# A change to a kernel

A Trainium2 kernel in Tile. Each change is traced through the code before it is run; then its result is given, and at the end why.

## The inputs

From the reference program:

~~~python
D_MODEL = 2048
BATCH = 1
SEQ = 256
DEPTH = 1
PLE_DIM = 256
MIX_WIDTH = D_MODEL
N_HEADS = 8
QK_NOPE_DIM = 128
QK_ROPE_DIM = 64
V_HEAD_DIM = 128
QK_HEAD_DIM = QK_NOPE_DIM + QK_ROPE_DIM
Q_LORA = 512
KV_LORA = 256
ATTN_WIDTH = N_HEADS * V_HEAD_DIM
ROPE_THETA = 10000.0
Q_BLOCK = 128
SSM_WIDTH = MIX_WIDTH - ATTN_WIDTH
SSM_GROUP = 16
SSM_GROUPS = SSM_WIDTH // SSM_GROUP
SSM_STATE = 64
DT_MIN = 1e-3
DT_MAX = 1e-1
N_IN = Q_LORA + KV_LORA + QK_ROPE_DIM + SSM_WIDTH
D_FF = int(math.ceil((8 * D_MODEL / 3) / 256) * 256)
EPS = 1e-6
kernel_name = "hybrid_mla_s5_parallel_heads"
_first_inputs = setup_inputs
_narrow_inputs = setup_inputs
~~~

The reference program's inputs, by name, type and shape:

~~~text
x: float32 [1, 256, 2048]
p: float32 [1, 1, 256, 256]
positions: int32 [1, 256]
g_mix_norm: float32 [1, 2048]
w_in: float32 [1, 2048, 1856]
g_q_lora: float32 [1, 512]
w_uq: float32 [1, 512, 1536]
g_kv_lora: float32 [1, 256]
w_ukv: float32 [1, 256, 2048]
g_q_head: float32 [1, 192]
g_k_head: float32 [1, 192]
lam_re: float32 [1, 64, 64]
lam_im: float32 [1, 64, 64]
log_dt: float32 [1, 64]
b_re: float32 [1, 64, 64, 16]
b_im: float32 [1, 64, 64, 16]
c_re: float32 [1, 64, 16, 64]
c_im: float32 [1, 64, 16, 64]
d_skip: float32 [1, 64, 16]
w_glu: float32 [1, 1024, 1024]
b_glu: float32 [1, 1024]
g_out_attn: float32 [1, 1024]
g_out_ssm: float32 [1, 1024]
w_o: float32 [1, 2048, 2048]
g_ffn_norm: float32 [1, 2048]
w_gate: float32 [1, 2048, 5632]
w_up: float32 [1, 2048, 5632]
w_down: float32 [1, 5632, 2048]
g_ple_norm: float32 [1, 2048]
w_ple_gate: float32 [1, 2048, 2048]
w_ple_proj: float32 [1, 256, 2048]
~~~

## The kernel

This version passes the check below. Parts that the changes do not touch are left out, as marked.

~~~python
import math
from collections import deque
from contextlib import ExitStack
import numpy as np
import concourse.bass as bass
import concourse.tile as tile
from concourse import mybir
from concourse._compat import with_exitstack
F32 = mybir.dt.float32
F32R = mybir.dt.float32r
I32 = mybir.dt.int32
AF = mybir.ActivationFunctionType
ALU = mybir.AluOpType
AX = mybir.AxisListType
D = 2048
TOK = 256
# ... lines 17 to 21 left out
MAGIC = 12582912.0
# ... lines 23 to 28 left out
SIN_SCALE = 6.283185
# ... lines 30 to 33 left out
class Slots:
# ... lines 35 to 45 left out
    def get(self, shape, name, dtype=F32):
        n = 0
        while True:
            t = self.try_get(shape, name, dtype)
            if t is not None:
                return t
            n += 1
            if n > 2000:
                raise RuntimeError(f"no slot for {name}: {self.held()}")
            yield None
    def get_n(self, n, shape, name, dtype=F32):
        k = 0
        while len(self.free) < n:
            k += 1
            if k > 2000:
                raise RuntimeError(f"no {n} slots for {name}: {self.held()}")
            yield None
        return [self.try_get(shape, name, dtype) for _ in range(n)]
    def put(self, *ts):
        for t in ts:
            tag, _ = self.own.pop(id(t))
            self.free.append(tag)
class Sched:
    SLACK = 2.5
    def __init__(self):
        self.tasks, self.flags = [], set()
        self.pe = self.dve = self.act = 0.0
    def add(self, gen, prio=1):
        if prio == 0:
            for v in gen:
                if v is None:
                    break
            else:
                return
        self.tasks.append([prio, gen])
        self.tasks.sort(key=lambda x: x[0])
# ... lines 82 to 95 left out
    def until(self, flag):
        n = 0
        while flag not in self.flags:
            self.step()
            self.pe += 1.0
            n += 1
            if n > 2000:
                raise RuntimeError(f"{flag} never comes")
class Weights:
    RAW, PART = 3, 4
    def __init__(self, nc, pool, sched):
        self.nc, self.pool, self.sched, self.chunks = nc, pool, sched, []
        self.raw, self.part, self.n_dma, self.n_split = {}, {}, 0, 0
        self.extra, self.native = {}, set()
    def block(self, w, k0, nk, c0, n):
        ids = []
        for k in range(k0, k0 + nk, 2):
            ids.append(len(self.chunks))
            self.chunks.append((w, k, c0, n))
        return ids
# ... lines 116 to 148 left out
        self.sched.pe = max(self.sched.pe, t)
# ... lines 150 to 157 left out
):
    nc = tc.nc
    V, A, T = nc.vector, nc.scalar, nc.tensor
    big = ctx.enter_context(tc.tile_pool(name="big", bufs=1))
    wts = ctx.enter_context(tc.tile_pool(name="wts", bufs=1))
    con = ctx.enter_context(tc.tile_pool(name="con", bufs=1))
    sml = ctx.enter_context(tc.tile_pool(name="sml", bufs=2))
    psa = ctx.enter_context(tc.tile_pool(name="psa", bufs=1, space=bass.MemoryType.PSUM))
    psb = ctx.enter_context(tc.tile_pool(name="psb", bufs=1, space=bass.MemoryType.PSUM))
    dram = ctx.enter_context(tc.tile_pool(name="scratch", bufs=1, space=bass.MemoryType.DRAM))
    S = Slots(big, [f"s{i}" for i in range(39)])
    PP = Slots(psb, [f"pp{i}" for i in range(4)])
# ... lines 170 to 187 stand in the diff
    blk["down"] = [W.block(w_down, 0, 44, 512 * b, 512) for b in range(4)]
    blk["ple"] = [W.block(w_ple_gate, 0, 16, 512 * b, 512) for b in range(4)]
    def wait_get(shape, name, dtype=F32):
        n = 0
        while True:
            t = S.try_get(shape, name, dtype)
            if t is not None:
                return t
            sched.step()
            sched.pe += 1.0
            n += 1
            if n > 2000:
                raise RuntimeError(f"no slot for {name}: {S.held()}")
    def wait_n(n, shape, name, dtype=F32):
        return [wait_get(shape, name, dtype) for _ in range(n)]
# ... lines 203 to 207 left out
    half_pi = con.tile([128, 1], F32, name="half_pi")
# ... lines 209 to 213 left out
    rx, rx2, fq, fq2, fk, fk2 = (stat(n, 2) for n in ("rx", "rx2", "fq", "fq2", "fk", "fk2"))
    r_a, r_s, r_f, r_p = (stat(n, 2) for n in ("r_a", "r_s", "r_f", "r_p"))
# ... lines 216 to 229 left out
        return any(a.tensor.name.startswith(("acc", "pp_")) for a in aps)
    def tt(o, a, b, op=ALU.mult):
        V.tensor_tensor(out=o, in0=a, in1=b, op=op)
        sched.dve += size(o) * 1.05e-3 + 0.1
    def ts(o, a, s1, s2=None, op0=ALU.mult, op1=ALU.add):
        V.tensor_scalar(out=o, in0=a, scalar1=s1, scalar2=s2, op0=op0, **({} if s2 is None else {"op1": op1}))
        sched.dve += size(o) * 0.55e-3 + 0.1
    def stt(o, a, s, b, op0=ALU.mult, op1=ALU.add):
        V.scalar_tensor_tensor(out=o, in0=a, scalar=s, in1=b, op0=op0, op1=op1)
        sched.dve += size(o) * 1.05e-3 + 0.1
    def act(o, i, f, **k):
        A.activation(out=o, in_=i, func=f, **k)
        sched.act += size(o) * 0.83e-3 + 0.19 + 0.09 * sum(n in k for n in ("accum_out",))
    def mm(o, a, b, start, stop):
        T.matmul(out=o, lhsT=a, rhs=b, start=start, stop=stop)
    def small(n):
        sched.pe += n
# ... lines 247 to 249 left out
        V.tensor_scalar(out=h, in0=v.bitcast(I32), scalar1=1, scalar2=None, op0=ALU.logical_shift_right)
        V.tensor_scalar(out=o.bitcast(I32), in0=h, scalar1=-1.0, scalar2=float(0x5F3759DF), op0=ALU.mult, op1=ALU.add)
        sched.dve += 0.6
        for _ in range(3):
# ... lines 254 to 256 left out
    def split(hi, lo, src, g=None):
# ... lines 258 to 263 left out
    def transpose(o, i, idt=None):
        T.transpose(out=o, in_=i, identity=ident if idt is None else idt)
        small(0.11)
# ... lines 267 to 278 left out
        return [psa.tile([128, 512], F32, tag="acc", bufs=4, name="acc") for _ in range(2)]
    def block(ids, lhs, need=None):
        accs = accs2()
        for i, cid in enumerate(ids):
            if need is not None:
                need(W.chunks[cid][1])
            chunk(cid, accs, lhs, i == 0, i == len(ids) - 1)
        return accs
    def pp_get(name):
        return PP.get([128, 512], "pp_" + name)
    def quarter(pt, i):
        return pt[:, i * 128:i * 128 + 128]
    def splits(*items):
        for hi, lo, src, g in items:
            if g is None:
                act(hi, src, AF.Copy)
            else:
                act(hi, src, AF.Copy, scale=g)
        yield None
        for hi, lo, src, g in items:
            if g is None:
                tt(lo, src, hi.bitcast(F32), ALU.subtract)
            else:
                stt(lo, src, g, hi.bitcast(F32), ALU.mult, ALU.subtract)
    st = {}
    def s5_params():
# ... lines 305 to 311 stand in the diff
        sub = [w[:, i] for w in ws for i in range(4)]
        lr, dt, xx, th, mg1, mgm, k1, r1, s1, c1, rm, sm, cm, prr, pri, tmp = sub
        zer = c1[:, :].rearrange("p (a b) -> p a b", b=64)[:, :, 0:48]
        nc.gpsimd.memset(zer, 0.0)
        nc.gpsimd.dma_start(out=kflat[:, 0:4, 0:48], in_=zer)
        nc.gpsimd.dma_start(out=kflat[:, 4:8, 0:48], in_=zer)
        NB = 160
        li = pr[:, 256:512]
        act(dt, pr[:, 512:768], AF.Exp)
        ts(lr, pr[:, 0:256], -1e-4, None, ALU.min)
# ... lines 322 to 349 left out
        act(cm, cm, AF.Sin, scale=-1.0, bias=half_pi)
# ... lines 351 to 359 left out
        V.reciprocal(out=den, in_=den)
        sched.dve += 1.0
        yield None
        ts(ar1, ar1, -1.0, None, ALU.add)
# ... lines 364 to 369 left out
        yield None
        tt(cre, cre, den)
        tt(cim, cim, t2, ALU.subtract)
        tt(prr, mgm, cm)
# ... lines 374 to 379 stand in the diff
        tt(t3, cim[:, :128], pri[:, :128])
        tt(tab[:, 1], cre[:, :128], pri[:, :128])
# ... lines 382 to 389 stand in the diff
        f4, f8 = lr[:, :32], lr[:, 32:64]
        kk = mg1
        ts(f4, rm[:, 224:256], INV_2PI)
        ts(f8, f4, 8.0, MAGIC, ALU.mult, ALU.add)
        ts(f8, f8, -MAGIC, None, ALU.add)
        stt(f8, f4, 8.0, f8, ALU.mult, ALU.subtract)
        V.tensor_copy(mg4[:, 0:32], mgm[:, 224:256])
        for f, t in ((f8, ta), (f4, tb)):
            t_ = t.rearrange("p (g a) -> p g a", a=8)
            tt(t_, f[:, :, None].to_broadcast([128, 32, 8]), a8c[:, None, :].to_broadcast([128, 32, 8]))
            ts(kk, t, MAGIC, -MAGIC, ALU.add, ALU.add)
            tt(t, t, kk, ALU.subtract)
# ... lines 402 to 436 stand in the diff
        br2, bi2 = (st["b2"][:, i].rearrange("p (g h) -> p g h", h=16) for i in range(2))
        cb = [c[:, 128:160, None].to_broadcast([128, 32, 16]) for c in (cre, cim)]
        e0, e1 = (et[:, 512 * i:512 * i + 512].rearrange("p (g h) -> p g h", h=16) for i in range(2))
        tt(e0, br2, cb[0])
        tt(e1, bi2, cb[1])
        yield 1
        for s in range(2):
            p = slice(64 * s, 64 * s + 64)
            tt(bb[0][p, :, 16 * s:16 * s + 16], e0[p], e1[p], ALU.subtract)
        yield 1
        tt(e0, bi2, cb[0])
        tt(e1, br2, cb[1])
        yield 1
        for s in range(2):
# ... lines 451 to 556 stand in the diff
                v = yield from S.get([128, 8, 2, 4, 16], "uv")
                i_ = acc[t].rearrange("p (r q i h) -> p q r i h", r=2, q=2, h=16)[:, ih]
                for j in range(4):
                    act(v[:, :, :, 3 - j, :].rearrange("p i r h -> p r i h"), i_, AF.Copy, scale=rxm[:, t, j:j + 1])
                yield None
                for i in range(8):
                    mm(pt[:, i * 64 + 32 * t:i * 64 + 32 * t + 32], v[:, i].rearrange("p r j h -> p (r j h)"),
                       st["sel"], True, True)
# ... lines 565 to 678 stand in the diff
        V.tensor_copy(pf, rt["pos"])
        for t in range(2):
            ts(ang[:, t], rt["invf"], pf[:, t:t + 1])
        ts(kq, ang, INV_2PI, MAGIC, ALU.mult, ALU.add)
        ts(kq, kq, -MAGIC, None, ALU.add)
        for c in (P1, P2, P3, P4):
            stt(ang, kq, -c, ang)
        ts(ang, ang, PI_F, -PI_F, ALU.min, ALU.max)
        yield None
        act(sn, ang, AF.Sin)
        act(co, ang, AF.Abs)
        act(co, co, AF.Sin, scale=-1.0, bias=half_pi)
        yield None
        for i, (g, tab) in enumerate(((0, co), (1, sn), (1, co), (0, sn), (2, co), (3, sn), (3, co), (2, sn))):
# ... lines 693 to 695 left out
    def rope(o, v, base, nh):
        rt = st["rope"]
        tb = [rt["tab"][:, base + i, :, None, :].to_broadcast([128, 2, nh, 32]) for i in range(4)]
        a, b = (rt["tmp"][:, i * 64 * nh:(i + 1) * 64 * nh].rearrange("p (t h d) -> p t h d", t=2, h=nh)
                for i in range(2))
        v1, v2, o1, o2 = v[:, :, :, 0:32], v[:, :, :, 32:64], o[:, :, :, 0:32], o[:, :, :, 32:64]
# ... lines 702 to 714 left out
    def z_task(name, n, nk, zh, zl, g0, acc, ssum, extra):
# ... lines 716 to 723 left out
        for i0 in range(0, nk, 2):
            pt = yield from pp_get("z")
# ... lines 726 to 769 left out
    def qkv_evac(b, acc, is_q):
        for t in range(2):
            if is_q:
                a3 = acc[t][:, 0:384].rearrange("p (h d) -> p h d", h=2)
                act(qs[b][:, 384 * t:384 * t + 384], acc[t][:, 0:384], AF.Copy)
                for d in range(2):
                    act(a3[:, d], a3[:, d], AF.Square, accum_out=ss_q[:, t, 2 * b + d:2 * b + d + 1])
            else:
                a3 = acc[t].rearrange("p (d e) -> p d e", d=2)
                act(ks_[b][:, 256 * t:256 * t + 256].rearrange("p (d e) -> p d e", d=2), a3[:, :, 0:128], AF.Copy)
                for d in range(2):
                    act(a3[:, d, 0:128], a3[:, d, 0:128], AF.Square, accum_out=ss_k[:, t, 2 * b + d:2 * b + d + 1])
# ... lines 782 to 788 stand in the diff
        krr = st["rope"]["krr"]
        qT, kT, rT = yield from S.get_n(3, [128, 2, 2, 256], "qkT", F32R)
        rope(qr, q[:, :, :, 128:192], 0, 2)
        yield 1
        tt(k, k, kn_s[:, :, hs, None].to_broadcast([128, 2, 2, 128]))
        tt(kr, krr[:, :, None, :].to_broadcast([128, 2, 2, 64]), kr_s[:, :, hs, None].to_broadcast([128, 2, 2, 64]))
# ... lines 795 to 797 left out
        for j, x_ in enumerate((q, k)):
            pt = yield from pp_get("qk")
            pts.append(pt)
# ... lines 801 to 807 left out
        pt = yield from pp_get("qk")
# ... lines 809 to 820 left out
    def head(b, d, qT, kT, rT, left):
# ... lines 822 to 855 left out
        V.reciprocal(out=sm, in_=sm)
# ... lines 857 to 877 left out
        oh, ol = st["o"]
# ... lines 879 to 901 left out
    def norm_task(xt, cb, ss, hi, lo, g0, flag):
        for t in range(2):
            pt = yield from pp_get("n")
            act(pt, xt(t, cb), AF.Square, accum_out=ss[:, cb, t:t + 1])
            PP.put(pt)
        for i0 in range(0, 4, 2):
            pt = yield from pp_get("n")
# ... lines 909 to 925 left out
    def tiles4(hi, lo, k0=0):
        def lhs(k, t):
            k -= k0
            s = slice(128 * t, 128 * t + 128)
            return hi[k // 4][:, k % 4, s], lo[k // 4][:, k % 4, s]
        return lhs
# ... lines 932 to 936 left out
    hh = wait_n(4, [128, 4, 256], "hh", F32R)
    hl = wait_n(4, [128, 4, 256], "hl", F32R)
    for q in range(4):
        for h in range(2):
            nc.sync.dma_start(out=xr[q][:, 2 * h:2 * h + 2, :], in_=xT[:, 4 * q + 2 * h:4 * q + 2 * h + 2, :])
            if q == 0:
                W.load_to(h)
        W.load_to(min(q + 1, 3))
    nc.gpsimd.dma_start(out=ident, in_=eye)
    rxm = stat("rxm", 2, 4)
    ms = con.tile([128, 36], F32, name="ms")
    nc.gpsimd.dma_start(out=ms, in_=sel)
    st["sel"], st["mk"] = ms[:, 0:32], ms[:, 32:36]
# ... lines 950 to 961 stand in the diff
                  "tmp": rs[:, 672:928]}
    wk_r = {n: rs[:, 672 + 64 * i:736 + 64 * i].rearrange("p (t d) -> p t d", t=2)
            for i, n in enumerate(("ang", "kq", "sn", "co"))}
    st["rope"].update(wk_r)
    st["rope"]["pos"] = rs[:, 928:930].bitcast(I32)
    st["rope"]["pf"] = rs[:, 930:932]
    nc.gpsimd.dma_start(out=st["rope"]["g"], in_=grope)
    nc.gpsimd.dma_start(out=st["rope"]["invf"], in_=ivf)
    nc.gpsimd.dma_start(out=st["rope"]["pos"], in_=pos)
    kr2 = con.tile([128, 2, 2, 64], F32, name="kr2")
    st["krraw"], st["rope"]["krr"] = kr2[:, 0], kr2[:, 1]
# ... lines 973 to 982 stand in the diff
            a, b = k // 4, k % 4
            split(hh[a][:, b], hl[a][:, b], xr[a][:, b], gc[:, G_MIX + k:G_MIX + k + 1])
    h_half(0)
    def setup_task():
        act(id_r, ident, AF.Copy)
        act(mask_r, cs[:, C_MASK:C_MASK + 128], AF.Copy)
        tt(gqk, gc[:, G_QN:G_QN + 1], gc[:, G_KN:G_KN + 1])
        ts(b_half, gc[:, B_GLU:B_GLU + 8], 0.5)
        ts(g_os, gc[:, G_OS:G_OS + 8], 0.5)
        yield 1
    lhs_h = tiles4(hh, hl)
    h_next = [1]
    def need_h(k):
        while h_next[0] < 8 and k + 2 >= 2 * h_next[0]:
            h_half(h_next[0])
            h_next[0] += 1
        if h_next[0] == 8:
            S.put(*xr)
            h_next[0] = 9
        if k == 4 and 9 != h_next[0] and "prm_on" not in sched.flags:
# ... lines 1003 to 1013 stand in the diff
            yield 1
        v = sml.tile([128, 2], F32, tag="fv", name="fv")
        tt(v, ss_x[:, 0], ss_x[:, 1], ALU.add)
        ts(v, v, 1.0 / D, EPS, ALU.mult, ALU.add)
        rsqrt(rx, v, 2)
# ... lines 1019 to 1040 stand in the diff
        sched.until("fk")
        for b in (2 * g, 2 * g + 1):
            ks_.append(wait_get([128, 1024], "k_tok"))
            vs.append(wait_get([128, 2, 2, 256], "v", F32R))
            qkv_evac(b, block(blk["ukv"][b], lhs_kv), False)
# ... lines 1046 to 1057 stand in the diff
        w, k, c0, n = W.chunks[blk["pp"][b][0]]
        raw = W.take(blk["pp"][b][0])[0]
        for kk in range(2):
            for t in range(2):
                mm(acc[t], pr32[:, kk, 128 * t:128 * t + 128], raw[:, kk], kk == 0, kk == 1)
            sched.pe += 1.75
            sched.step()
        pj = wait_get([128, 2, 512], "pj")
        for t in range(2):
            act(pj[:, t], acc[t], AF.Copy)
# ... lines 1068 to 1092 stand in the diff
    def glu_out(b, acc):
        for c in range(4):
            act(sg[b][:, c], acc[c][:, 0:256], AF.Tanh, scale=0.5, bias=b_half[:, 4 * b + c:4 * b + c + 1])
        yield None
        for c in range(4):
            stt(yf[b][:, c], sg[b][:, c], 1.0, yf[b][:, c], ALU.add, ALU.mult)
        yield None
        yield from splits(*((sh[b][:, c], sl[b][:, c], yf[b][:, c], g_os[:, 4 * b + c:4 * b + c + 1])
                            for c in range(4)))
        act(sg[b], yf[b], AF.Square)
        sched.flags.add(f"s{b}")
        yield None
        if b == 1:
# ... lines 1106 to 1113 left out
            ts(v, pp[:, 0:2], 0.25 / 1024.0, EPS, ALU.mult, ALU.add)
            PP.put(pp)
            rsqrt(r_s, v, 2)
            S.put(*sg)
            sched.flags.add("os")
    for b in range(2):
        acc = accs2() + accs2()
        ids = blk["glu"][b]
        for i, cid in enumerate(ids):
# ... lines 1123 to 1128 stand in the diff
                ah, al = yh[yk[0]][:, yk[1]], yl[yk[0]][:, yk[1]]
                for c in range(4):
                    o = acc[c][:, 0:256]
                    cc = slice(128 * c, 128 * c + 128)
                    mm(o, wh[:, kk, cc], ah, i == 0 and kk == 0, False)
                    mm(o, wh[:, kk, cc], al, False, False)
                    mm(o, wl[:, kk, cc], ah, False, i == len(ids) - 1 and kk == 1)
                sched.pe += 1.3
# ... lines 1137 to 1144 stand in the diff
    for b in range(4):
# ... lines 1146 to 1153 stand in the diff
    def gate_task(b):
        h = yield from S.get([128, 4, 256], "gh", F32R)
        l = yield from S.get([128, 4, 256], "gl", F32R)
        gh.append(h)
        gl.append(l)
        f2 = lambda a: a.rearrange("p k n -> p (k n)")
        for i0 in range(0, 4, 2):
            pt = yield from pp_get("g")
            for i in range(2):
                for t in range(2):
                    transpose(quarter(pt, 2 * i + t), wsg[b % 2][:, t, (i0 + i) * 128:(i0 + i) * 128 + 128])
            yield None
            yield from splits((f2(h[:, i0:i0 + 2]), f2(l[:, i0:i0 + 2]), pt, None))
# ... lines 1167 to 1170 left out
    for b in range(11):
        acc = block(blk["gu"][b][0], lhs_f, need_f if b == 0 else None)
# ... lines 1173 to 1176 left out
        acc = block(blk["gu"][b][1], lhs_f)
# ... lines 1178 to 1185 left out
    for b in range(4):
        ph.append(wait_get([128, 4, 256], "ph", F32R))
        pl.append(wait_get([128, 4, 256], "pl", F32R))
        acc = block(blk["down"][b], lhs_g, need_g)
# ... lines 1190 to 1201 left out
    for b in range(4):
        acc = block(blk["ple"][b], lhs_h2, need_p)
# ... lines 1204 to 1219 left out
def _layout(inp):
# ... lines 1221 to 1232 left out
    gr = np.stack([gq[128:160], gq[160:192], gk[128:160], gk[160:192]])
    a["grope"] = np.broadcast_to(gr[None], (128, 4, 32))
    prm = []
    for n in ("lam_re", "lam_im", "log_dt"):
        v = f(n)
        if v.ndim == 1:
            v = np.broadcast_to(v[:, None], (64, 64))
        v = v.reshape(2, 2, 16, 64)
        e = np.broadcast_to(v.transpose(1, 2, 0, 3)[:, None], (2, 4, 16, 2, 64)).reshape(128, 128)
        s = v.transpose(1, 3, 0, 2).reshape(128, 1, 32)
        prm.append(np.concatenate([e, np.broadcast_to(s, (128, 4, 32)).reshape(128, 128)], 1))
    a["prm"] = np.stack(prm, 1)
# ... lines 1245 to 1252 stand in the diff
    a["c2"] = np.stack([f(n).reshape(2, 2, 16, 16, 64).transpose(1, 4, 0, 2, 3).reshape(128, 512)
                        for n in ("c_re", "c_im")], 1)
# ... lines 1255 to 1261 stand in the diff
    inv = 1.0 / (np.float32(10000.0) ** (np.arange(0, 64, 2, dtype=np.float32) / np.float32(64.0)))
    a["ivf"] = np.broadcast_to(inv.astype(np.float32)[None], (128, 32))
    q = np.arange(128)
    a["sel"] = np.concatenate([q[:, None] // 4 == np.arange(32), q[:, None] % 4 == np.arange(4)], 1).astype(np.float32)
    for n in ("w_in", "w_uq", "w_ukv", "w_glu", "w_o", "w_gate", "w_up", "w_down", "w_ple_gate", "w_ple_proj"):
        a[n] = f(n)
    return a
def kernel(**inputs):
# ... lines 1270 to 1273 left out
    for name, v in _layout(inputs).items():
        v = np.ascontiguousarray(v)
        arrays[f"in_{name}_dram"] = v
        args.append(nc.dram_tensor(f"in_{name}_dram", v.shape, mybir.dt.from_np(v.dtype), kind="ExternalInput").ap())
    args.append(nc.dram_tensor("out_0_dram", (TOK, D), F32, kind="ExternalOutput").ap())
# ... lines 1279 to 1282 left out
~~~

## The check

Each version is built for the chip and then run in the instruction-level simulator with its race detector on. The run must end, and the outputs must be finite and agree with the reference within bounds. A version can fail by a data race, a semaphore race, a deadlock, NaN or inf, wrong values, a read of memory that it has not written, or a refusal by the build. The simulator fills memory that was never written with NaN and refuses most reads of bytes that still belong to an earlier tile. Tile gives a tile its slot at its first write; tiles of one tag take their slots in the order in which the code first writes them, while other ready work may be reordered; a deadlock over slots is found when the kernel is built.

## Change 1, to the kernel above

~~~diff
--- before.py
+++ after.py
@@ -170,18 +170,20 @@
     sched = Sched()
     W = Weights(nc, wts, sched)
     blk = {}
+    blk["u"] = [W.block(w_in, 0, 16, 832 + 512 * b, 512) for b in range(2)]
     blk["zq"] = W.block(w_in, 0, 16, 0, 512)
     blk["zkv"] = W.block(w_in, 0, 16, 512, 320)
     blk["uq"], blk["ukv"] = [], []
-    for g in range(2):
+    def qkv_blocks(g):
         blk["uq"] += [W.block(w_uq, 0, 4, 384 * b, 384) for b in (2 * g, 2 * g + 1)]
         blk["ukv"] += [W.block(w_ukv, 0, 2, 512 * b, 512) for b in (2 * g, 2 * g + 1)]
-    blk["u"] = [W.block(w_in, 0, 16, 832 + 512 * b, 512) for b in range(2)]
+    qkv_blocks(0)
     blk["pp"] = [W.block(w_ple_proj, 0, 2, 512 * b, 512) for b in range(4)]
     W.native.update(i for b in blk["pp"] for i in b)
+    blk["glu"] = [W.block(w_glu, 0, 8, 512 * b, 512) for b in range(2)]
+    qkv_blocks(1)
+    blk["wos"] = [W.block(w_o, 8, 8, 512 * b, 512) for b in range(4)]
     blk["woa"] = [W.block(w_o, 0, 8, 512 * b, 512) for b in range(4)]
-    blk["glu"] = [[W.block(w_glu, k, 2, 512 * b, 512)[0] for k in (0, 2, 4, 6)] for b in range(2)]
-    blk["wos"] = [W.block(w_o, 8, 8, 512 * b, 512) for b in range(4)]
     blk["gu"] = []
     for b in range(11):
         blk["gu"].append((W.block(w_gate, 0, 16, 512 * b, 512), W.block(w_up, 0, 16, 512 * b, 512)))
@@ -305,7 +307,6 @@
         pr = st["prm"]
         m = st["cs"][:, C_MEXP:C_MEXP + 256]
         a8c = st["cs"][:, C_A8:C_A8 + 8]
-        ddt = pr[:, 768:896].rearrange("p (i h) -> p i h", h=16)
         kpad = dram.tile([4, 2, 16, 8, 112], F32, name="kpad")
         kflat = kpad.rearrange("q s h i e -> (q s h) i e")
         ws = yield from S.get_n(4, [128, 4, 256], "wp")
@@ -374,6 +375,8 @@
         tt(cim, cim, den)
         tt(pri, mgm, sm)
         yield None
+        ddt = cm[:, 0:128].rearrange("p (i h) -> p i h", h=16)
+        nc.gpsimd.dma_start(out=ddt, in_=dd)
         tab = s1.rearrange("p (r n) -> p r n", r=2)
         t3, t4 = c1[:, :128], c1[:, 128:256]
         tt(tab[:, 0], cre[:, :128], prr[:, :128])
@@ -382,8 +385,8 @@
         tt(tab[:, 0], tab[:, 0], t3, ALU.subtract)
         tt(t4, cim[:, :128], prr[:, :128])
         tt(tab[:, 1], tab[:, 1], t4, ALU.add)
-        dtab = dram.tile([2, 128, 128], F32, name="dtab")
-        nc.gpsimd.dma_start(out=dtab.rearrange("r p n -> p r n"), in_=tab)
+        dtab = dram.tile([2, 2, 128, 64], F32, name="dtab")
+        nc.gpsimd.dma_start(out=dtab.rearrange("r q p n -> p r q n"), in_=tab.rearrange("p r (q n) -> p r q n", q=2))
         yield None
         keep = yield from S.get([128, 3, 256], "keep")
         ta, tb, mg4 = (keep[:, i] for i in range(3))
@@ -402,35 +405,7 @@
         st["keep"] = keep
         yield 1
         bc = st["c2"]
-        cr2, ci2 = (bc[:, i].rearrange("p (g h) -> p g h", h=16) for i in range(2))
-        pw = [q[:, 128:256].rearrange("p (l g) -> p g l", l=4)[:, :, :, None] for q in (prr, pri)]
         et = yield from S.get([128, 1024], "et")
-        ff = []
-        for rho in range(2):
-            g = slice(16 * rho, 16 * rho + 16)
-            fre = yield from S.get([128, 16, 64], "fre")
-            fim = yield from S.get([128, 16, 64], "fim")
-            ff.append((fre, fim))
-            act(fre[:, :, 0:16], cr2[:, g], AF.Copy)
-            act(fim[:, :, 0:16], ci2[:, g], AF.Copy)
-            shp = [128, 16, 3, 16]
-            crb, cib = (c[:, g, None, :].to_broadcast(shp) for c in (cr2, ci2))
-            ar, ai = (q[:, g, 0:3].to_broadcast(shp) for q in pw)
-            f0, f1 = (f[:, :, 16:64].rearrange("p g (l h) -> p g l h", l=3) for f in (fre, fim))
-            e = et[:, 0:768].rearrange("p (g l h) -> p g l h", g=16, l=3)
-            tt(f0, crb, ar)
-            yield 1
-            tt(e, cib, ai)
-            yield 1
-            tt(f1, crb, ai)
-            yield 1
-            tt(f0, f0, e, ALU.subtract)
-            yield 1
-            tt(e, cib, ar)
-            yield 1
-            tt(f1, f1, e, ALU.add)
-            yield 1
-        st["F"] = ff
         bb = yield from S.get_n(2, [128, 32, 32], "bb")
         for b_ in bb:
             nc.gpsimd.memset(b_, 0.0)
@@ -451,106 +426,111 @@
             p = slice(64 * s, 64 * s + 64)
             stt(bb[1][p, :, 16 * s:16 * s + 16], e0[p], -1.0, e1[p], ALU.mult, ALU.subtract)
         yield 1
-        S.put(st["b2"], bc, st["cs"], *ws)
+        S.put(st["b2"], st["cs"], st["prm"], et, *ws[:3])
+        st.update(bb=bb, dtab=dtab, kpad=kpad, kflat=kflat, ddt=ddt, ws3=ws[3],
+                  pw=[q[:, 128:256].rearrange("p (l g) -> p g l", l=4)[:, :, :, None] for q in (prr, pri)],
+                  cc=[bc[:, i].rearrange("p (g h) -> p g h", h=16) for i in range(2)])
         sched.flags.add("params")
+    def cmul(o0, o1, e, a, b):
+        tt(o0, a[0], b[0])
+        yield 1
+        tt(e, a[1], b[1])
+        yield 1
+        tt(o1, a[0], b[1])
+        yield 1
+        tt(o0, o0, e, ALU.subtract)
+        yield 1
+        tt(e, a[1], b[0])
+        yield 1
+        tt(o1, o1, e, ALU.add)
+        yield 1
+    def s5_tables(rho):
+        while "params" not in sched.flags:
+            yield None
+        dtab, kpad, kflat, ddt, bb = (st[n] for n in ("dtab", "kpad", "kflat", "ddt", "bb"))
+        tre, tim, bre, bim = yield from S.get_n(4, [128, 1024], "e")
+        for i, t in enumerate((tre, tim)):
+            src = bass.AP(tensor=dtab.tensor, offset=dtab.offset + (2 * i + rho) * 8192,
+                          ap=[[1024, 8], [0, 16], [1, 1024]])
+            nc.gpsimd.dma_start(out=t, in_=src)
+        for i, t in enumerate((bre, bim)):
+            nc.gpsimd.dma_start(out=t, in_=bE[:, i, rho * 1024:rho * 1024 + 1024])
+        fre, fim, et = yield from S.get_n(3, [128, 16, 64], "f")
+        g = slice(16 * rho, 16 * rho + 16)
+        shp = [128, 16, 3, 16]
+        act(fre[:, :, 0:16], st["cc"][0][:, g], AF.Copy)
+        act(fim[:, :, 0:16], st["cc"][1][:, g], AF.Copy)
+        f0, f1, e = (f[:, :, 16:64].rearrange("p g (l h) -> p g l h", l=3) for f in (fre, fim, et))
+        yield from cmul(f0, f1, e, [c[:, g, None, :].to_broadcast(shp) for c in st["cc"]],
+                        [q[:, g, 0:3].to_broadcast(shp) for q in st["pw"]])
         kp = yield from pp_get("k")
-        for g in range(32):
-            rho, i = g // 16, g % 16
+        hp = slice(64 * rho, 64 * rho + 64)
+        for i in range(16):
             ih, i8 = i // 8, i % 8
-            q = ih * 2 + rho
+            q = rho * 2 + ih
             o = kp[32 * q:32 * q + 32, i8 * 64:i8 * 64 + 64]
             for r in range(2):
-                T.matmul(out=o, lhsT=bb[r][:, g], rhs=ff[rho][r][:, i, :], start=(r == 0), stop=(r == 1),
+                T.matmul(out=o, lhsT=bb[r][:, 16 * rho + i], rhs=(fre, fim)[r][:, i, :], start=(r == 0), stop=(r == 1),
                          tile_position=(0, 32 * q))
             small(0.12)
-            if g % 8 == 7:
-                yield 1
-        yield None
-        kv = kp.rearrange("p (i e) -> p i e", i=8)
+        yield None
         ks = yield from S.get([128, 8, 64], "ks")
-        act(ks, kv, AF.Copy)
-        yield None
-        tt(ks[:, :, 0:16], ks[:, :, 0:16], ddt, ALU.add)
+        act(ks[hp], kp[hp].rearrange("p (i e) -> p i e", i=8), AF.Copy)
+        yield None
+        tt(ks[hp, :, 0:16], ks[hp, :, 0:16], ddt[hp], ALU.add)
         PP.put(kp)
-        nc.gpsimd.dma_start(out=kflat[:, :, 48:112], in_=ks)
-        S.put(ks, pr, *bb)
-        yield 1
-        ee = []
+        nc.gpsimd.dma_start(out=kflat[hp, :, 48:112], in_=ks[hp])
+        S.put(ks)
+        yield 1
+        ef = et.rearrange("p i e -> p (i e)")
+        ere, eim = yield from S.get_n(2, [128, 1024], "e")
+        yield from cmul(ere, eim, ef, (tre, tim), (bre, bim))
+        S.put(tre, tim, bre, bim, et)
+        mt = yield from S.get([128, 16, 64], "mt")
+        KS = 8 * 112
         for ih in range(2):
-            tre, tim, bre, bim, ere = yield from S.get_n(5, [128, 1024], "e")
-            for i, t in enumerate((bre, bim)):
-                nc.gpsimd.dma_start(out=t, in_=bE[:, i, ih * 1024:ih * 1024 + 1024])
-            for i, t in enumerate((tre, tim)):
-                src = bass.AP(tensor=dtab.tensor, offset=dtab.offset + i * 16384 + ih * 1024,
-                              ap=[[2048, 8], [0, 16], [1, 1024]])
-                nc.gpsimd.dma_start(out=t, in_=src)
-            yield None
-            yield None
-            yield None
-            tt(ere, tre, bre)
-            yield 1
-            tt(et, tim, bim)
-            yield 1
-            tt(tre, tre, bim)
-            yield 1
-            tt(ere, ere, et, ALU.subtract)
-            yield 1
-            tt(tim, tim, bre)
-            yield 1
-            tt(tre, tre, tim, ALU.add)
-            yield 1
-            S.put(tim, bre, bim)
-            ee.append((ere, tre))
-        st["E"] = ee
-        S.put(et)
-        mt = yield from S.get_n(2, [128, 8, 2, 64], "mt")
-        KS = 8 * 112
-        for rho in range(2):
-            for ih in range(2):
-                for s in range(2):
-                    off = ((ih * 2 + rho) * 2 + s) * 16 * KS
-                    src = bass.AP(tensor=kpad.tensor, offset=kpad.offset + off,
-                                  ap=[[16, 4], [KS, 16], [112, 8], [1, 64]])
-                    nc.gpsimd.dma_start(out=mt[ih][64 * s:64 * s + 64, :, rho, :], in_=src)
-        st["M"] = mt
-        yield 1
-    def rot_tables():
-        while "keep" not in st:
+            for s in range(2):
+                off = ((rho * 2 + ih) * 2 + s) * 16 * KS
+                src = bass.AP(tensor=kpad.tensor, offset=kpad.offset + off,
+                              ap=[[16, 4], [KS, 16], [112, 8], [1, 64]])
+                nc.gpsimd.dma_start(out=mt[64 * s:64 * s + 64, 8 * ih:8 * ih + 8, :], in_=src)
+        if rho == 1:
+            S.put(st["c2"], st["ws3"], *bb)
+        st["tab", rho] = mt, (ere, eim), (fre, fim)
+        sched.flags.add(f"tab{rho}")
+        yield 1
+    def rot_tables(rho):
+        while "params" not in sched.flags:
             yield None
         ta, tb, mg4 = (st["keep"][:, i] for i in range(3))
         ta, tb = (t.rearrange("p (g a) -> p g a", a=8) for t in (ta, tb))
-        rot = []
-        for rho in range(2):
-            g = slice(16 * rho, 16 * rho + 16)
-            cf, sf, dc = yield from S.get_n(3, [128, 1024], "rot")
-            d3 = dc.rearrange("p (g c) -> p g c", c=64)
-            act(d3, mg4[:, 16 * rho:16 * rho + 16, None].to_broadcast([128, 16, 64]), AF.Copy)
-            tt(sf.rearrange("p (g a b) -> p g a b", a=8, b=8), ta[:, g, :, None].to_broadcast([128, 16, 8, 8]),
-               tb[:, g, None, :].to_broadcast([128, 16, 8, 8]), ALU.add)
-            yield 1
-            ts(cf, sf, MAGIC, -MAGIC, ALU.add, ALU.add)
-            yield 1
-            tt(sf, sf, cf, ALU.subtract)
-            yield None
-            act(cf, sf, AF.Abs)
-            V.memset(d3[:, :, 0:1], 0.0)
-            yield 1
-            rot.append((cf, sf, dc))
-        yield None
-        for cf, sf, dc in rot:
-            act(cf, cf, AF.Sin, scale=-SIN_SCALE, bias=half_pi)
-            yield 1
-            act(sf, sf, AF.Sin, scale=SIN_SCALE)
-            yield 1
-        S.put(st["keep"])
-        st["rot"] = rot
+        g = slice(16 * rho, 16 * rho + 16)
+        cf, sf, dc = yield from S.get_n(3, [128, 1024], "rot")
+        d3 = dc.rearrange("p (g c) -> p g c", c=64)
+        act(d3, mg4[:, 16 * rho:16 * rho + 16, None].to_broadcast([128, 16, 64]), AF.Copy)
+        tt(sf.rearrange("p (g a b) -> p g a b", a=8, b=8), ta[:, g, :, None].to_broadcast([128, 16, 8, 8]),
+           tb[:, g, None, :].to_broadcast([128, 16, 8, 8]), ALU.add)
+        yield 1
+        ts(cf, sf, MAGIC, -MAGIC, ALU.add, ALU.add)
+        yield 1
+        tt(sf, sf, cf, ALU.subtract)
+        yield None
+        act(cf, sf, AF.Abs)
+        V.memset(d3[:, :, 0:1], 0.0)
+        yield 1
+        act(cf, cf, AF.Sin, scale=-SIN_SCALE, bias=half_pi)
+        act(sf, sf, AF.Sin, scale=SIN_SCALE)
+        yield 1
+        if rho == 1:
+            S.put(st["keep"])
+        st["rot", rho] = cf, sf, dc
+        sched.flags.add(f"rot{rho}")
     def u_task(s, acc):
         if s == 0:
             for t in range(2):
                 ts(rxm[:, t], st["mk"], rx[:, t:t + 1])
-        while "um" not in st:
-            st["um"] = yield from S.get_n(2, [128, 16, 64], "um")
-        um = st["um"]
+        um = yield from S.get([128, 16, 64], "um")
+        st["um", s] = um
         for ih in range(2):
             pt = yield from pp_get("u")
             for t in range(2):
@@ -565,114 +545,99 @@
                 small(0.6)
                 S.put(v)
             yield None
-            act(um[s][:, 8 * ih:8 * ih + 8].rearrange("p i c -> p (i c)"), pt, AF.Copy)
+            act(um[:, 8 * ih:8 * ih + 8].rearrange("p i c -> p (i c)"), pt, AF.Copy)
             PP.put(pt)
         sched.flags.add(f"um{s}")
-    def s5_main():
-        while "um1" not in sched.flags:
-            yield None
-        um = st["um"]
-        while "rot" not in st or "M" not in st:
-            yield None
-        mt, ee, ff, rot = st["M"], st["E"], st["F"], st["rot"]
-        wv = []
-        tm = yield from S.get_n(2, [128, 1024], "tm")
-        for rho in range(2):
-            cf, sf, dc = rot[rho]
-            wre, wim = yield from S.get_n(2, [128, 1024], "w")
-            wv.append((wre, wim))
-            for iq in range(4):
-                pv = yield from pp_get("v")
-                for i4 in range(4):
-                    i = 4 * iq + i4
-                    for s in range(2):
-                        for r in range(2):
-                            T.matmul(out=pv[64 * s:64 * s + 64, r * 256 + i4 * 64:r * 256 + i4 * 64 + 64],
-                                     lhsT=ee[i // 8][r][64 * s:64 * s + 64,
-                                                        (i % 8) * 128 + rho * 64:(i % 8) * 128 + rho * 64 + 64],
-                                     rhs=um[rho][64 * s:64 * s + 64, i, :], start=True, stop=True,
-                                     tile_position=(64 * s, 64 * s))
-                small(1.0)
-                yield None
-                h = slice(256 * iq, 256 * iq + 256)
-                vr, vi = pv[:, 0:256], pv[:, 256:512]
-                tt(wre[:, h], cf[:, h], vr)
-                tt(tm[0][:, h], sf[:, h], vi)
-                tt(wim[:, h], cf[:, h], vi)
-                tt(tm[1][:, h], sf[:, h], vr)
-                PP.put(pv)
-                yield 1
-            tt(wre, wre, tm[0], ALU.add)
+    def s5_half(rho):
+        while not {f"um{rho}", f"tab{rho}", f"rot{rho}"} <= sched.flags:
+            yield None
+        um = st["um", rho]
+        mt, ee, (fre, fim) = st["tab", rho]
+        cf, sf, dc = st["rot", rho]
+        wre, wim, *tm = yield from S.get_n(4, [128, 1024], "w")
+        for iq in range(4):
+            pv = yield from pp_get("v")
+            for i4 in range(4):
+                i = 4 * iq + i4
+                for s in range(2):
+                    p = slice(64 * s, 64 * s + 64)
+                    for r in range(2):
+                        T.matmul(out=pv[p, r * 256 + i4 * 64:r * 256 + i4 * 64 + 64],
+                                 lhsT=ee[r][p, i * 64:i * 64 + 64], rhs=um[p, i, :], start=True, stop=True,
+                                 tile_position=(64 * s, 64 * s))
+            small(1.0)
+            yield None
+            h = slice(256 * iq, 256 * iq + 256)
+            vr, vi = pv[:, 0:256], pv[:, 256:512]
+            tt(wre[:, h], cf[:, h], vr)
+            tt(tm[0][:, h], sf[:, h], vi)
+            tt(wim[:, h], cf[:, h], vi)
+            tt(tm[1][:, h], sf[:, h], vr)
+            PP.put(pv)
             yield 1
-            tt(wim, wim, tm[1], ALU.subtract)
+        tt(wre, wre, tm[0], ALU.add)
+        yield 1
+        tt(wim, wim, tm[1], ALU.subtract)
+        yield 1
+        S.put(*ee)
+        for w in (wre, wim):
+            V.tensor_tensor_scan(out=w, data0=dc, data1=w, initial=0.0, op0=ALU.mult, op1=ALU.add)
+            sched.dve += 1.2
             yield 1
-        for e in ee:
-            S.put(*e)
-        y3 = [[], [], []]
-        for rho in range(2):
-            cf, sf, dc = rot[rho]
-            wre, wim = wv[rho]
-            for w in (wre, wim):
-                V.tensor_tensor_scan(out=w, data0=dc, data1=w, initial=0.0, op0=ALU.mult, op1=ALU.add)
-                sched.dve += 1.2
-                yield 1
-            sre = yield from S.get([128, 16, 64], "sre")
-            sim = wre.rearrange("p (g c) -> p g c", c=64)
-            V.memset(sre[:, :, 0:1], 0.0)
-            wr_, wi_, c_, s_, t_ = (q.rearrange("p (g c) -> p g c", c=64)[:, :, 0:63] for q in (wre, wim, cf, sf, tm[0]))
-            o0, o1 = sre[:, :, 1:64], sim[:, :, 1:64]
-            tt(o0, c_, wr_)
-            yield 1
-            tt(t_, s_, wi_)
-            yield 1
-            tt(wi_, c_, wi_)
-            yield 1
-            tt(o0, o0, t_, ALU.subtract)
-            yield 1
-            tt(t_, s_, wr_)
-            yield 1
-            stt(o1, t_, -1.0, wi_, ALU.mult, ALU.subtract)
-            V.memset(sim[:, :, 0:1], 0.0)
-            yield 1
-            S.put(wim, cf, sf, dc)
-            fre, fim = ff[rho]
-            if rho == 0:
-                for lst, n, d in zip(y3, ("yf", "yh", "yl"), (F32, F32R, F32R)):
-                    lst += yield from S.get_n(2, [128, 4, 256], n, d)
-            for ih in range(2):
-                pf = yield from pp_get("y")
-                for i8 in range(8):
-                    i = 8 * ih + i8
-                    for s in range(2):
-                        p = slice(64 * s, 64 * s + 64)
-                        o = pf[p, i8 * 64:i8 * 64 + 64]
-                        T.matmul(out=o, lhsT=um[rho][p, i, :], rhs=mt[ih][p, i8, rho, :], start=True, stop=False,
+        sre = yield from S.get([128, 16, 64], "sre")
+        sim = wre.rearrange("p (g c) -> p g c", c=64)
+        V.memset(sre[:, :, 0:1], 0.0)
+        wr_, wi_, c_, s_, t_ = (q.rearrange("p (g c) -> p g c", c=64)[:, :, 0:63] for q in (wre, wim, cf, sf, tm[0]))
+        o0, o1 = sre[:, :, 1:64], sim[:, :, 1:64]
+        tt(o0, c_, wr_)
+        yield 1
+        tt(t_, s_, wi_)
+        yield 1
+        tt(wi_, c_, wi_)
+        yield 1
+        tt(o0, o0, t_, ALU.subtract)
+        yield 1
+        tt(t_, s_, wr_)
+        yield 1
+        stt(o1, t_, -1.0, wi_, ALU.mult, ALU.subtract)
+        V.memset(sim[:, :, 0:1], 0.0)
+        yield 1
+        S.put(wim, cf, sf, dc)
+        yf = yield from S.get([128, 4, 256], "yf")
+        yh, yl = yield from S.get_n(2, [128, 4, 256], "yhl", F32R)
+        for ih in range(2):
+            pf = yield from pp_get("y")
+            for i8 in range(8):
+                i = 8 * ih + i8
+                for s in range(2):
+                    p = slice(64 * s, 64 * s + 64)
+                    o = pf[p, i8 * 64:i8 * 64 + 64]
+                    T.matmul(out=o, lhsT=um[p, i, :], rhs=mt[p, i, :], start=True, stop=False,
+                             tile_position=(64 * s, 64 * s))
+                    for r, (a, f) in enumerate(((sre, fre), (sim, fim))):
+                        T.matmul(out=o, lhsT=a[p, i, :], rhs=f[p, i, :], start=False, stop=(r == 1),
                                  tile_position=(64 * s, 64 * s))
-                        for r, (a, f) in enumerate(((sre, fre), (sim, fim))):
-                            T.matmul(out=o, lhsT=a[p, i, :], rhs=f[p, i, :], start=False, stop=(r == 1),
-                                     tile_position=(64 * s, 64 * s))
-                small(3.0)
-                yield None
-                yg = yield from S.get([128, 4, 128], "yg")
-                act(yg.rearrange("p l (i h) -> p i l h", h=16), pf.rearrange("p (i l h) -> p i l h", i=8, l=4),
-                    AF.Gelu_apprx_tanh)
-                PP.put(pf)
-                yield None
-                pt = yield from pp_get("yt")
-                for l in range(4):
-                    transpose(quarter(pt, l), yg[:, l])
-                yield None
-                for s in range(2):
-                    act(y3[0][rho][:, 2 * s + ih].rearrange("p (c l) -> p c l", l=4),
-                        pt.rearrange("p (l s c) -> p s c l", l=4, s=2)[:, s], AF.Copy)
-                PP.put(pt)
-                S.put(yg)
-            S.put(sre, wre, fre, fim)
-            yield from splits((y3[1][rho], y3[2][rho], y3[0][rho], None))
-            st["y"] = y3
-            sched.flags.add(f"y{rho}")
-            yield 1
-        S.put(*tm, *um, *mt)
+            small(3.0)
+            yield None
+            yg = yield from S.get([128, 4, 128], "yg")
+            act(yg.rearrange("p l (i h) -> p i l h", h=16), pf.rearrange("p (i l h) -> p i l h", i=8, l=4),
+                AF.Gelu_apprx_tanh)
+            PP.put(pf)
+            yield None
+            pt = yield from pp_get("yt")
+            for l in range(4):
+                transpose(quarter(pt, l), yg[:, l])
+            yield None
+            for s in range(2):
+                act(yf[:, 2 * s + ih].rearrange("p (c l) -> p c l", l=4),
+                    pt.rearrange("p (l s c) -> p s c l", l=4, s=2)[:, s], AF.Copy)
+            PP.put(pt)
+            S.put(yg)
+        S.put(sre, wre, fre, fim, um, mt, *tm)
+        yield from splits((yh, yl, yf, None))
+        st["y", rho] = yf, yh, yl
+        sched.flags.add(f"y{rho}")
+        yield 1
     def rope_prep():
         rt = st["rope"]
         pf, ang, kq, sn, co = rt["pf"], rt["ang"], rt["kq"], rt["sn"], rt["co"]
@@ -782,7 +747,7 @@
                 v4 = vs[b].rearrange("p a t (d e) -> p a t d e", d=2)
                 split(v4[:, 0, t], v4[:, 1, t], a3[:, :, 128:256], fk[:, t:t + 1])
     def head_pair(b):
-        while f"norms{b // 2}" not in sched.flags or "params" not in sched.flags:
+        while f"norms{b // 2}" not in sched.flags:
             yield None
         q, qr, k, kr = pair_views(b)
         hs = slice(2 * b, 2 * b + 2)
@@ -950,12 +915,9 @@
     cs = wait_get([128, N_C], "cs")
     st["cs"] = cs
     nc.gpsimd.dma_start(out=cs, in_=cst)
-    pr = wait_get([128, 896], "prm")
+    pr = wait_get([128, 768], "prm")
     st["prm"] = pr
-    nc.gpsimd.dma_start(out=pr[:, 0:768], in_=prm.rearrange("p a b -> p (a b)"))
-    nc.gpsimd.dma_start(out=pr[:, 768:896], in_=dd.rearrange("p a b -> p (a b)"))
-    pr32 = wait_get([128, 2, 256], "pr32")
-    nc.gpsimd.dma_start(out=pr32, in_=pT)
+    nc.gpsimd.dma_start(out=pr, in_=prm.rearrange("p a b -> p (a b)"))
     rs = wait_get([128, 1024], "rope")
     st["rope"] = {"tab": rs[:, 0:512].rearrange("p (i t d) -> p i t d", i=8, t=2),
                   "g": rs[:, 512:640].rearrange("p (g d) -> p g d", g=4), "invf": rs[:, 640:672],
@@ -973,10 +935,10 @@
     xt_ = wait_n(2, [128, 2, 1024], "x_tok") if False else [wait_get([128, 1024], "x_tok") for _ in range(4)]
     b2t, c2t = wait_n(2, [128, 2, 512], "b2c2")
     st["b2"], st["c2"] = b2t, c2t
-    W.extra[7] = [(c2t, c2)]
-    W.extra[8] = [(b2t, b2)]
+    W.extra[10] = [(c2t, c2)]
+    W.extra[9] = [(b2t, b2)]
     for i in range(4):
-        W.extra[9 + i] = [(xt_[i], x[128 * (i // 2):128 * (i // 2) + 128, 1024 * (i % 2):1024 * (i % 2) + 1024])]
+        W.extra[5 + i] = [(xt_[i], x[128 * (i // 2):128 * (i // 2) + 128, 1024 * (i % 2):1024 * (i % 2) + 1024])]
     def h_half(q):
         for i in range(2):
             k = 2 * q + i
@@ -1003,11 +965,7 @@
             sched.flags.add("prm_on")
             sched.add(s5_params(), 3)
             sched.add(setup_task(), 2)
-    acc = block(blk["zq"], lhs_h, need_h)
     def x_stats():
-        yield None
-        yield None
-        yield None
         for i, xt in enumerate(xt_):
             act(xt, xt, AF.Square, accum_out=ss_x[:, i % 2, i // 2:i // 2 + 1])
             S.put(xt)
@@ -1019,22 +977,36 @@
         tt(rx2, rx, rx)
         sched.flags.add("rx")
         yield 1
+    sched.add(x_stats(), 0)
+    acc = block(blk["u"][0], lhs_h, need_h)
+    sched.until("rx")
+    sched.add(rot_tables(0), 2)
+    sched.add(s5_tables(0), 2)
+    sched.add(s5_half(0), 2)
+    sched.add(rot_tables(1), 3)
+    sched.add(s5_tables(1), 3)
+    sched.add(s5_half(1), 3)
+    sched.add(u_task(0, acc), 0)
+    acc = block(blk["u"][1], lhs_h)
+    sched.until("um0")
+    sched.add(u_task(1, acc), 0)
     zqh = wait_get([128, 4, 256], "zqh", F32R)
     zql = wait_get([128, 4, 256], "zql", F32R)
     zk = wait_get([128, 2, 2, 256], "zk", F32R)
+    acc = block(blk["zq"], lhs_h)
     sched.add(z_task("zq", 512, 4, zqh, zql, G_QL, acc, ss_z, False), 0)
-    sched.add(x_stats(), 1)
+    sched.until("um1")
     acc = block(blk["zkv"], lhs_h)
     sched.add(z_task("zkv", 320, 2, zk[:, 0], zk[:, 1], G_KVL, acc, ss_kv, True), 0)
+    S.put(*hh, *hl)
     sched.until("zq")
-    sched.until("rx")
     sched.until("rope")
     lhs_q = lambda k, t: (zqh[:, k, 128 * t:128 * t + 128], zql[:, k, 128 * t:128 * t + 128])
     lhs_kv = lambda k, t: (zk[:, 0, k, 128 * t:128 * t + 128], zk[:, 1, k, 128 * t:128 * t + 128])
     sched.until("zkv")
     sched.add(latent_norms(), 0)
     st["o"] = ([], [])
-    for g in range(2):
+    def qkv(g):
         for b in (2 * g, 2 * g + 1):
             qs.append(wait_get([128, 1024], "q_tok"))
             qkv_evac(b, block(blk["uq"][b], lhs_q), True)
@@ -1046,12 +1018,9 @@
         sched.add(head_norms(g), 0)
         for b in (2 * g, 2 * g + 1):
             sched.add(head_pair(b), 1)
-    S.put(zqh, zql, zk)
-    for b in range(2):
-        sched.add(u_task(b, block(blk["u"][b], lhs_h)), 0)
-    S.put(*hh, *hl)
-    sched.add(rot_tables(), 2)
-    sched.add(s5_main(), 1)
+    qkv(0)
+    pr32 = wait_get([128, 2, 256], "pr32")
+    nc.gpsimd.dma_start(out=pr32, in_=pT)
     pjd = dram.tile([4, 2, 128, 512], F32, name="pjd")
     for b in range(4):
         acc = accs2()
@@ -1068,25 +1037,8 @@
             nc.gpsimd.dma_start(out=pjd[b, t], in_=pj[:, t])
         S.put(pj)
     S.put(pr32)
-    sched.until("oa")
-    S.put(rs)
-    xs = [wait_n(2, [128, 1024], "xs") for _ in range(2)]
-    for t in range(2):
-        for h in range(2):
-            nc.gpsimd.dma_start(out=xs[t][h], in_=x[128 * t:128 * t + 128, 1024 * h:1024 * h + 1024])
-    def xv(t, cb):
-        return xs[t][cb // 2][:, 512 * (cb % 2):512 * (cb % 2) + 512]
-    def residual(acc, r, cb):
-        for t in range(2):
-            stt(xv(t, cb), acc[t], r[:, t:t + 1], xv(t, cb))
-    oh, ol = st["o"]
-    lhs_o = tiles4(oh, ol)
-    for b in range(4):
-        acc = block(blk["woa"][b], lhs_o)
-        residual(acc, r_a, b)
-    S.put(*oh, *ol)
     sched.until("y0")
-    yf, yh, yl = st["y"]
+    yf, yh, yl = ([st["y", 0][i]] for i in range(3))
     sg = wait_n(2, [128, 4, 256], "sg")
     sh = wait_n(2, [128, 4, 256], "sh", F32R)
     sl = wait_n(2, [128, 4, 256], "sl", F32R)
@@ -1123,6 +1075,9 @@
             w, k, c0, n = W.chunks[cid]
             if i == 2:
                 sched.until("y1")
+                if b == 0:
+                    for l, t in zip((yf, yh, yl), st["y", 1]):
+                        l.append(t)
             wh, wl = W.take(cid)
             for kk in range(2):
                 yk = (k + kk) // 4, (k + kk) % 4
@@ -1137,8 +1092,17 @@
                 sched.step()
         sched.add(glu_out(b, acc), 0)
     S.put(*yh, *yl)
-    fh = wait_n(4, [128, 4, 256], "fh", F32R)
-    fl = wait_n(4, [128, 4, 256], "fl", F32R)
+    qkv(1)
+    S.put(zqh, zql, zk)
+    xs = [wait_n(2, [128, 1024], "xs") for _ in range(2)]
+    for t in range(2):
+        for h in range(2):
+            nc.gpsimd.dma_start(out=xs[t][h], in_=x[128 * t:128 * t + 128, 1024 * h:1024 * h + 1024])
+    def xv(t, cb):
+        return xs[t][cb // 2][:, 512 * (cb % 2):512 * (cb % 2) + 512]
+    def residual(acc, r, cb):
+        for t in range(2):
+            stt(xv(t, cb), acc[t], r[:, t:t + 1], xv(t, cb))
     lhs_s = tiles4(sh, sl, 8)
     def need_s(k):
         sched.until(f"s{(k - 8) // 4}")
@@ -1146,8 +1110,18 @@
         acc = block(blk["wos"][b], lhs_s, need_s)
         sched.until("os")
         residual(acc, r_s, b)
+    S.put(*sh, *sl)
+    sched.until("oa")
+    S.put(rs)
+    oh, ol = st["o"]
+    lhs_o = tiles4(oh, ol)
+    fh = wait_n(4, [128, 4, 256], "fh", F32R)
+    fl = wait_n(4, [128, 4, 256], "fl", F32R)
+    for b in range(4):
+        acc = block(blk["woa"][b], lhs_o)
+        residual(acc, r_a, b)
         sched.add(norm_task(xv, b, ss_f, fh, fl, G_FFN, "hf"), 0)
-    S.put(*sh, *sl)
+    S.put(*oh, *ol)
     lhs_f = tiles4(fh, fl)
     wsg = wait_n(2, [128, 2, 512], "wsg")
     gh, gl = [], []
@@ -1245,8 +1219,8 @@
     be, b2 = [], []
     for n in ("b_re", "b_im"):
         v = f(n).reshape(2, 2, 16, 64, 16)
-        e = v.transpose(1, 4, 2, 0, 3)[:, None]
-        be.append(np.broadcast_to(e, (2, 4, 16, 16, 2, 64)).reshape(128, 2048))
+        e = v.transpose(1, 4, 0, 2, 3)[:, None]
+        be.append(np.broadcast_to(e, (2, 4, 16, 2, 16, 64)).reshape(128, 2048))
         b2.append(v.transpose(1, 3, 0, 2, 4).reshape(128, 512))
     a["bE"] = np.stack(be, 1)
     a["b2"] = np.stack(b2, 1)
@@ -1255,7 +1229,7 @@
     dsk = f("d_skip").reshape(2, 2, 2, 8, 16)
     dd = np.zeros((2, 2, 2, 16, 8, 16), np.float32)
     for h in range(16):
-        dd[:, :, :, h, :, h] = dsk.transpose(2, 0, 1, 3, 4)[:, :, :, :, h]
+        dd[:, :, :, h, :, h] = dsk.transpose(0, 2, 1, 3, 4)[:, :, :, :, h]
     a["dd"] = dd.reshape(128, 8, 16)
     a["cst"] = _constants()
     a["eye"] = np.eye(128, dtype=np.float32)
~~~

### Trace

1. Hunks in order.
   - Weight blocks: chunk order becomes u, zq, zkv, q/k/v of group 0, pp, glu, q/k/v of group 1, wos, woa.
   - `s5_params`: `ddt` moves from `pr` into `cm[:, 0:128]`, with its own DMA.
   - `dtab` becomes `[2, 2, 128, 64]`.
   - The F tables leave `s5_params`. `S.put` there frees `b2`, `cs`, `prm`, `et` and `ws[:3]`.
   - New `cmul` and `s5_tables(rho)`: kp quadrant `q = rho * 2 + ih`, and E, M, F per half.
   - `rot_tables` and `s5_main` are split per `rho`. `um` is taken per half.
   - `head_pair` loses its wait on "params".
   - `prm` shrinks to 768 columns and `pr32` moves later.
   - `W.extra` keys: x_tok moves from 9..12 to 5..8, b2 to 9, c2 to 10.
   - `x_stats` loses three `yield None` and goes from prio 1 after the first block to prio 0 before it.
   - The main order becomes u0, u1, zq, zkv, qkv(0), pp, glu, qkv(1), wos, woa.
   - `_layout`: bE and dd are transposed anew.

2. Chunk order against use. Main takes u[0], u[1], zq, zkv, uq[0..1], ukv[0..1], pp, glu, uq[2..3], ukv[2..3], wos, woa. The list is built in that order. A glu block over k 0..7 in steps of 2 gives the same four chunks as before, so `i == 2` is k = 4, where "y1" is awaited. The order agrees.

3. dtab layout. The write is `"r q p n -> p r q n"` from columns (q n). The read offset is `(2 * i + rho) * 8192`, and 128 * 64 = 8192. Each of the 8 partition groups takes 1024 = 16 rows of 64. The `prm` layout gives p = (s, l, i16) and columns (rho, n), so group = (s, l) and free = (i, n). `lhsT=ee[r][p, i * 64:i * 64 + 64]` matches. For bE, v has axes (rho, s, i, n, h), and transpose(1,4,0,2,3) gives s, h, rho, i, n. The slice `rho * 1024` then gives (i, n). The values agree.

4. kp and kpad. For rho = 0, q is 0 or 1, so partitions 0..63; for rho = 1, partitions 64..127. `hp` covers exactly those. The M read uses `((rho * 2 + ih) * 2 + s) * 16 * KS`, which is row 32q + 16s, as the write through `(q s h)` lays it out. dd's transpose(0,2,1,3,4) turns (rho, s, ih) into (rho, ih, s), the same row order. Each `start` matmul clears a bank × quadrant, as the Trainium skill's PSUM page states, but the groups follow one another and each is complete before the next starts, so no open sum is lost.

5. Does `ddt` in `cm` clobber a live value? `cm` is the first quarter of ws[3]. `tt(prr, mgm, cm)` precedes the DMA in code, so Tile orders the overwrite. `ws[:3]` is freed, while `pw` and `ddt` live in ws[3], kept as `ws3` until rho == 1. Closed by `S.put(st["c2"], st["ws3"], *bb)`, provided half 1 does not finish before half 0. Half 0 has the better priority; the body of `step` is left out.

6. `head_pair` without "params". What it may need from setup is `gqk`, `id_r` and `mask_r`, written in `setup_task`, prio 2, queued with `prm_on` while the first block runs. `head_pair` enters only after two u blocks, zq and zkv, with "um1" and "norms0" awaited. The exact step is in left-out lines, and nothing printed shows a failure.

7. `x_stats`, the moved reader. Question: who writes `xt_` before its first `act`? The only printed writer is
   `W.extra[5 + i] = [(xt_[i], x[...])]`,
   a DMA that the weight loader attaches to keys 5, 6, 7 and 8. The body of the loader is left out. The printed calls before this point are `W.load_to(h)` for h = 0 and 1, and `W.load_to(min(q + 1, 3))`, so at most index 3. They also stand before `W.extra` is filled, so none of them can have emitted these copies.

8. When does `x_stats` run? `sched.add(x_stats(), 0)` enters
   `if prio == 0: for v in gen: if v is None: break` with `else: return`.
   The generator's yields are now only `yield 1`: one in the loop after `S.put(xt)`, and one at the end. The three `yield None` are gone. So the `for` never breaks and the whole generator is drained inside `add`.
   - i = 0: `act(xt, xt, AF.Square, accum_out=ss_x[:, 0, 0:1])`, then `S.put(xt)`.
   - i = 1: the same into `ss_x[:, 1, 0:1]`.
   - i = 3: the last, into `ss_x[:, 1, 1:2]`.
   Then v, `rsqrt(rx, v, 2)`, `rx2`, and flag "rx".

9. Does anything between the extra assignments and that `add` load chunks? The lines there are `def h_half`, `h_half(0)`, `def setup_task`, `lhs_h`, `h_next`, `def need_h` and `def x_stats`. `h_half(0)` only calls `split` on xr. The first `block`, which takes chunks 0..7 and drives loading, is the next line: `acc = block(blk["u"][0], lhs_h, need_h)`. So all four squares are emitted before the DMA that brings x.

10. Could Tile put the DMA first? Its dependencies follow the order in which the code emits accesses. The square comes first and the later DMA becomes a write after it. It also comes after `S.put(xt)`, into a handle already returned to the free list. In the earlier form the generator was added after a whole block and with prio 1, whose `add` does not run it at once; both delays are gone.

11. What does the square read? x_tok takes its slots through `wait_get` while xr, hh, hl, cs, pr and rs are all still held, so fresh tags are likely. Their first write would be the very instruction that reads them. The bytes are unwritten, which the simulator holds as NaN. If a tag had served before, the bytes would belong to an earlier tile. Either way the read is illegal. Left to run, `rx` would be NaN and would reach `rxm` and the u path.

12. Slot pressure, briefly. With both halves' tables and rotations open, a tally can reach about 39 slots: hh and hl 8, rs, c2, ws3, keep, bb 2, um 2, zq/zk 3, rot 6, tables 14. `rot_tables(1)` returns `keep`, and hh and hl return after zkv. This is tight, but no printed line shows a certain cycle.

13. Weighing. The table and layout changes agree. The certain fault is the square of x_tok emitted before its load, on every schedule, since `add` drains a generator that has no `None`. It comes early in the program. The forecast is a read of memory that was never written; NaN in rx would be its consequence, and a build complaint about the late DMA into a returned tile is a lesser alternative.

Verdict before the run: it reads memory that it has not written, or goes out of bounds (chance of passing: 5 in 100).

### Result

The version read memory that it had not written, or went out of bounds.

~~~text
RuntimeError: Attempt to read data for sbuf tensor x_tok_148 (id: 56) accessed memory that's uninitialized
~~~

## Trying a fix

Steps 7 to 9 found it: `x_tok_148` is one of the four `xt_` tiles, squared while `add` drains `x_stats` ahead of the block whose chunks carry `W.extra` 5 to 8. The repair calls `sched.add(x_stats(), 0)` after that block, still before `until("rx")`.

~~~diff
--- before.py
+++ after.py
@@ -978,6 +978,6 @@
         sched.flags.add("rx")
         yield 1
+    acc = block(blk["u"][0], lhs_h, need_h)
     sched.add(x_stats(), 0)
-    acc = block(blk["u"][0], lhs_h, need_h)
     sched.until("rx")
     sched.add(rot_tables(0), 2)
~~~

Block u[0] takes chunks 0 to 7, so the copies on 5, 6 and 7 precede the squares. That the copy on 8 precedes them too is likely but rests on left-out lines. The four x_tok slots return later than before. Copies of b2 and c2 on 9 and 10, and the slot total near 39, could show a second fault; still, a pass is the likelier outcome. Chance of passing: 77 in 100.

The patched version passed the check.

The run bears out the cure: with the squares emitted after block u[0], the check passed, though not on a chip. It confirms that the copy on index 8 had been emitted by then, which the try guessed from the left-out loader. Given up is queuing the task ahead of u[0].

## Why change 1 failed

A tile has to be written, in the order in which the code emits accesses, before it is first read: Tile builds its waits from that order and cannot make an earlier read wait for a later write. Here the order is set by `add`, which at prio 0 runs a generator until it yields None.

Before the change, a whole block came first, and prio 1 kept `add` from running the task at once. A run on the chip would likely be wrong too: it would square whatever the slot held, giving a wrong `rx` (not run).

The trace in hindsight. Steps 7 to 9 decided it, and they hold. The result settles step 11's doubt between fresh bytes and an earlier tile's bytes: the message says uninitialized. Steps 5, 6 and 7 lean on left-out lines (`step`, the head code, the loader). Step 12's tally of 39 names no certain cycle; the patched version, which differs only in where `x_stats` is added, passed, so the table, layout, `ddt` and slot questions gave no failure there.

To carry over. When a generator task is moved ahead of the block that drives loading, loses its `yield None` or is given prio 0, check whether `add` now runs its reads before the DMA that fills its inputs has been emitted.
